# A change to a kernel

A Trainium2 kernel in raw Bass. Each change is traced through the code before it is run; then its result is given, and at the end why.

## The inputs

From the reference program:

~~~python
D_MODEL = 1024
BATCH = 1
SEQ = 1024
DEPTH = 1
D_MIX = 2 * D_MODEL
D_SSM = D_MIX // 2
SSM_HEAD_DIM = 64
SSM_HEADS = D_SSM // SSM_HEAD_DIM
SSM_GROUPS = 2
SSM_HEADS_PER_GROUP = SSM_HEADS // SSM_GROUPS
D_STATE = 128
D_CONV = 5
CHUNK = 128
D_XBC = D_SSM + 2 * SSM_GROUPS * D_STATE
D_ATTN = D_MIX - D_SSM
ATTN_HEADS = 8
ATTN_HEAD_DIM = D_ATTN // ATTN_HEADS // 2
ATTN_V_DIM = 2 * ATTN_HEAD_DIM
Q_BLOCK = 128
D_IN_PROJ = D_SSM + D_XBC + 2 * SSM_HEADS + 4 * D_ATTN
ALPHA = (2.0 * DEPTH) ** 0.25
BETA = (8.0 * DEPTH) ** -0.25
LN_EPS = 1e-5
RMS_EPS = 1e-5
_first_inputs = first_inputs
_narrow_inputs = first_inputs
CHUNK_2 = 64
D_MIX_2 = D_MODEL
HEAD_DIM = 64
GROUP_W = D_MIX_2 // 4
A_GROUPS = GROUP_W // HEAD_DIM
A_BLOCK = 128
B_HEADS = GROUP_W // HEAD_DIM
B_PREV_CHUNKS = 8
B_BAND = (B_PREV_CHUNKS + 1) * CHUNK_2
REL_CLIP = 128
C_HEADS = GROUP_W // HEAD_DIM
IDX_HEADS = 8
IDX_DIM = 64
TOPK_MAX = 256
T5_BUCKETS = 32
T5_MAX_DIST = 128
N_MEM = 256
def setup_inputs(seed=0):
    out = dict(first_inputs(seed))
    for name, value in second_inputs(seed + 1).items():
        if name != "x":
            out[name + "_2"] = value
    for name, value in third_inputs(seed + 2).items():
        if name != "x":
            out[name + "_3"] = value
    return out
def setup_inputs(seed=0):
    import zlib
    import numpy as np
    out = dict(_drawn_inputs(seed))
    spreads = {}
    factors = {'sinks_3': 2.82, 'norm_mlp_g_3': 2.714}
    for name, (base, spread) in spreads.items():
        noise = np.random.default_rng([zlib.crc32(name.encode()), seed]).standard_normal(out[name].shape)
        drawn = base * np.exp(spread * noise) if base else spread * noise
        out[name] = __import__('jax').numpy.asarray(drawn.astype(out[name].dtype))
    for name, factor in factors.items():
        out[name] = (out[name] * factor).astype(out[name].dtype)
    return out
~~~

## The kernel

This version passes the check below. Parts that the changes do not touch are left out, as marked.

~~~python
import math
from contextlib import ExitStack
import concourse.bass as bass
from concourse import mybir
P = 128
D = 1024
S = 1024
ST = S // P
KT = D // P
F32 = mybir.dt.float32
F32R = mybir.dt.float32r
ALU = mybir.AluOpType
ACT = mybir.ActivationFunctionType
MASKED = -1e30
TAKEN = -3e38
HEADS = 16
# ... lines 17 to 28 left out
TOPK = 256
IDX_HEADS = 8
# ... lines 31 to 78 left out
class Steps:
    def __init__(self, sem):
        self.sem, self.n = sem, 0
    def mark(self, instruction):
        instruction.then_inc(self.sem, 1)
        self.n += 1
class Transfers:
    def __init__(self, S, name, lanes, order=()):
        self.sems, self.values, self.n = [S[f"{name}{i}"] for i in range(lanes)], [0] * lanes, 0
        self.order = list(order)
        self.at = {x: (self.sems[i % lanes], 16 * (i // lanes + 1)) for i, x in enumerate(self.order)}
# ... lines 90 to 97 left out
        self.at[name] = (self.sems[lane], self.values[lane])
# ... lines 99 to 102 left out
        self.nc, self.prefix, self.at, self.end = nc, prefix, start, end
    def take(self, name, shape, dtype=F32):
        n = 4
        for k in shape[1:]:
            n *= k
        t = self.nc.alloc_sbuf_tensor_at(f"{self.prefix}_{name}", shape, dtype, offset=self.at)
        self.at += (n + 31) // 32 * 32
        assert self.at <= self.end, (self.prefix, name, self.at, self.end)
        return t[tuple(slice(None) for _ in shape)]
    def several(self, name, count, shape, dtype=F32):
        return [self.take(f"{name}{i}", shape, dtype) for i in range(count)]
# ... lines 114 to 150 left out
def norm_stats(K, v, s, src):
    for i in range(src.shape[1] // 512):
        K.vs.mark(v.bn_stats(s[:, 6 * i:6 * i + 6], src[:, i * 512:(i + 1) * 512]))
    v.wait_ge(K.vs.sem, K.vs.n)
    K.vs.mark(v.bn_aggr(s[:, 12:14], s[:, 0:6 * (src.shape[1] // 512)]))
    v.wait_ge(K.vs.sem, K.vs.n)
    return v.tensor_scalar(s[:, 14:15], s[:, 13:14], LN_EPS, None, ALU.add)
def norm_scale(K, v, s, out, src, g, b):
    K.vs.mark(v.reciprocal(s[:, 14:15], s[:, 14:15]))
    K.vs.mark(v.scalar_tensor_tensor(out, src, s[:, 12:13], g, ALU.subtract, ALU.mult))
    v.wait_ge(K.vs.sem, K.vs.n)
    return v.scalar_tensor_tensor(out, out, s[:, 14:15], b, ALU.mult, ALU.add)
def square_stats(K, v, s, junk, src, eps):
    K.vs.mark(v.tensor_tensor_reduce(junk, src, src, 1.0 / src.shape[1], 0.0, ALU.mult, ALU.add, s[:, 0:1]))
    v.wait_ge(K.vs.sem, K.vs.n)
    return v.tensor_scalar(s[:, 1:2], s[:, 0:1], eps, None, ALU.add)
def square_scale(K, v, s, out, src, g):
    K.vs.mark(v.reciprocal(s[:, 1:2], s[:, 1:2]))
    v.wait_ge(K.vs.sem, K.vs.n)
# ... lines 170 to 179 left out
    sp, S, L, dr, m = K.sp, K.S, K.loads, K.dr, K.p1
# ... lines 181 to 211 left out
    a, S, m = K.a, K.S, K.p1
# ... lines 213 to 217 left out
    v, S, m = K.v, K.S, K.p1
    v.wait_ge(S["nw_hi"], item + 1)
    v.tensor_tensor(m.wlo[item % 4], m.stage[item % 2], m.whi[item % 4], ALU.subtract).then_inc(S["nw_lo"], 1)
def dve_norm(K):
    v, S, m = K.v, K.S, K.p1
# ... lines 223 to 232 left out
    def gated(n):
        v.wait_ge(S["nat_act"], n + 1)
        if n == 4 * ST:
            v.wait_ge(*K.loads["subln"])
            K.vs.mark(v.tensor_scalar(m.sub, m.sub, 1.0 - LAM_INIT, None, ALU.mult))
            v.wait_ge(K.vs.sem, K.vs.n)
        tile = m.out[n % 4].rearrange("p (h e) -> p h e", h=4)
        v.tensor_tensor(tile, tile, over(m.sub, 1, 4), ALU.mult).then_inc(S["nat_g"], 1)
    def normed(st):
# ... lines 242 to 249 left out
        v.wait_ge(K.vs.sem, K.vs.n)
# ... lines 251 to 272 left out
    a, S, m = K.a, K.S, K.p1
# ... lines 274 to 296 left out
def pe_norm(K):
    pe, S, m = K.pe, K.S, K.p1
# ... lines 299 to 315 left out
    def turn(st):
# ... lines 317 to 332 left out
    g, S, m = K.g, K.S, K.p1
# ... lines 334 to 353 left out
def norm_over(K, e):
# ... lines 355 to 359 left out
    for name, _, _ in ROW_KINDS:
        e.wait_ge(*K.loads[("row", name)])
# ... lines 362 to 395 left out
    sp, S, L, dr, m = K.sp, K.S, K.loads, K.dr, K.p2
# ... lines 397 to 413 left out
def pe_conv(K):
    pe, S, m = K.pe, K.S, K.p2
# ... lines 416 to 422 left out
    for r in range(14):
        turn = r - 2
        if r == 13:
            pe_quarters(K, QK_FIRST)
        if turn >= 0 and CONV_TILES[turn] < 10:
# ... lines 428 to 431 left out
            elif n == 5:
                pe.wait_ge(S["steps"], 1)
# ... lines 434 to 438 left out
            pe.wait_ge(S["conv_silu"], turn + 1)
# ... lines 440 to 458 left out
def act_conv(K):
    a, S, m = K.a, K.S, K.p2
# ... lines 461 to 469 left out
    for r in range(14):
        turn, silu = r - 2, r - 1
# ... lines 472 to 498 left out
        if r == 2:
            a.wait_ge(S["dt_v"], 1)
            K.as_.mark(a.activation(u, K.spare, ACT.Abs))
            a.wait_ge(K.as_.sem, K.as_.n)
# ... lines 503 to 506 left out
        if r == 8:
            a.wait_ge(S["cum_sub"], 1)
            a.activation(K.carry, K.bank[7][:, 0:256].rearrange("p (s n) -> p s n", s=ST), ACT.Exp).then_inc(S["steps"], 1)
            a.activation(K.to_end, K.to_end, ACT.Exp).then_inc(S["steps"], 1)
            a.activation(K.from_start, K.cum, ACT.Exp).then_inc(S["steps"], 1)
def dve_conv(K):
    v, S, vs, m = K.v, K.S, K.vs, K.p2
    def then(instruction):
        vs.mark(instruction)
        v.wait_ge(vs.sem, vs.n)
# ... lines 517 to 523 left out
    v.wait_ge(vs.sem, vs.n)
# ... lines 525 to 545 left out
    steps = time_steps()
    v.wait_ge(*K.loads["conv_w"])
    for r in range(12):
# ... lines 549 to 579 left out
        if r == 9:
            v.wait_ge(S["steps"], 2)
# ... lines 582 to 584 left out
    g, S, m = K.g, K.S, K.p2
# ... lines 586 to 603 left out
        at = []
# ... lines 605 to 613 left out
    pe, S = K.pe, K.S
# ... lines 615 to 626 left out
    a, S, qk = K.a, K.S, K.p3.qk
# ... lines 628 to 637 left out
    v, S = K.v, K.S
# ... lines 639 to 652 left out
    sp, S, L, m = K.sp, K.S, K.loads, K.p3
# ... lines 654 to 700 left out
def pe_turned(K, c):
    pe, S, m = K.pe, K.S, K.p3
    pe.wait_ge(S["sc_misc"], K.misc_order.index(("turn", c)))
# ... lines 704 to 708 left out
    pe, S, m = K.pe, K.S, K.p3
# ... lines 710 to 784 left out
def misc_order():
    order = []
# ... lines 787 to 795 left out
    a, S, m = K.a, K.S, K.p3
# ... lines 797 to 850 left out
def pool_scan(K):
    g, S, m = K.g, K.S, K.p3
# ... lines 853 to 889 left out
    for c in range(ST + 1):
# ... lines 891 to 900 left out
        for done in range(c - 1, c) if 0 < c < ST - 1 else range(ST - 2, ST) if c == ST else ():
            g.wait_ge(S["sc_misc"], K.misc_order.index(("turn", done)) + 1)
            K.stores.start(g, ("y", done), K.yT_dram[0:KT, :, done * P:(done + 1) * P].rearrange("k p s -> p k s"), m.outT if done < ST - 1 else m.E)
def lambda_dots(K):
    v, S, lq = K.v, K.S, K.p4.lq
# ... lines 906 to 909 left out
def lambda_sum(K):
# ... lines 911 to 913 left out
    v.wait_ge(K.vs.sem, K.vs.n)
    K.vs.mark(v.tensor_scalar(lam[:, 2:3], lam[:, 2:3], -LAM_INIT, None, ALU.add))
def dve_scan(K):
    v, S, vs, m = K.v, K.S, K.vs, K.p3
    conv_over(K, v)
    def then(instruction):
        vs.mark(instruction)
        v.wait_ge(vs.sem, vs.n)
# ... lines 922 to 944 left out
    def matrix(c, gr):
        v.wait_ge(S["sc_exp"], 2 * c + gr + 1)
        v.wait_ge(vs.sem, vs.n)
# ... lines 948 to 958 left out
    def gated(c):
# ... lines 960 to 966 left out
        v.wait_ge(vs.sem, vs.n)
# ... lines 968 to 972 left out
    v.wait_ge(vs.sem, vs.n)
# ... lines 974 to 997 left out
    for c in range(ST + 1):
# ... lines 999 to 1004 left out
        if 0 < c < ST:
# ... lines 1006 to 1008 left out
            else:
                v.wait_ge(S["sc_m"], K.misc_order.index(("turn", c - 2)) + 1)
# ... lines 1011 to 1033 left out
    S = K.S
# ... lines 1035 to 1044 left out
    sp, S, L, dr, m = K.sp, K.S, K.loads, K.dr, K.p4
# ... lines 1046 to 1082 left out
    pe, S, m = K.pe, K.S, K.p4
# ... lines 1084 to 1134 left out
def act_att(K):
    a, S, m = K.a, K.S, K.p4
    for r in range(UNITS + 6):
        u = r - 4
        if 0 <= u < UNITS:
# ... lines 1140 to 1142 left out
            a.activation(m.junk, K.bank[u % 2][:, 0:P], ACT.Square, accum_out=K.stat[u % 12][:, 7:8]).then_inc(S["att_sq"], 1)
# ... lines 1144 to 1150 left out
        if r < UNITS:
            s = K.stat[r % 12]
            for i, mp in enumerate((m.map0[r % 3], m.map1[r % 2])):
                a.wait_ge(S["att_shift"], 2 * r + i + 1)
                a.activation(mp, mp, ACT.Exp, bias=s[:, i:i + 1], scale=-1.0, accum_out=s[:, 2 + i:3 + i]).then_inc(S["att_exp"], 1)
# ... lines 1156 to 1163 left out
def dve_att(K):
    v, S, vs, m = K.v, K.S, K.vs, K.p4
    def then(instruction):
        vs.mark(instruction)
        v.wait_ge(vs.sem, vs.n)
# ... lines 1169 to 1213 left out
    g, S, m = K.g, K.S, K.p4
# ... lines 1215 to 1227 left out
    S = K.S
# ... lines 1229 to 1235 left out
    sp, S, L, m = K.sp, K.S, K.loads, K.p5
# ... lines 1237 to 1249 left out
        for step in range(3):
            act_group_step(K, g, step)
def act_group_step(K, g, step):
    a, S, m = K.a, K.S, K.p5
# ... lines 1254 to 1274 left out
        for step in range(3):
            dve_group_step(K, g, step)
def dve_group_step(K, g, step):
    v, S, m = K.v, K.S, K.p5
# ... lines 1279 to 1295 left out
    sp, S, L, m = K.sp, K.S, K.loads, K.p5
# ... lines 1297 to 1315 left out
    pe, S, m = K.pe, K.S, K.p5
# ... lines 1317 to 1330 left out
def pe_out1(K):
    pe, S, m = K.pe, K.S, K.p5
# ... lines 1333 to 1338 left out
    def turn(n):
# ... lines 1340 to 1360 left out
    for n, kind in TAIL1:
# ... lines 1362 to 1373 left out
    a, S, m = K.a, K.S, K.p5
# ... lines 1375 to 1379 left out
    for n, kind in [(st, "turn") for st in range(4)] + TAIL1:
# ... lines 1381 to 1395 left out
    g, S, m = K.g, K.S, K.p5
# ... lines 1397 to 1404 left out
def dve_out1(K):
    v, S, vs, m = K.v, K.S, K.vs, K.p5
# ... lines 1407 to 1411 left out
    def first(st):
# ... lines 1413 to 1419 left out
        v.wait_ge(vs.sem, vs.n)
        v.wait_ge(S["pj_std"], st + 1)
        v.scalar_tensor_tensor(r, r, s[:, 14:15], m.b, ALU.mult, ALU.add).then_inc(S["pj_r"], 1)
    def second(st):
# ... lines 1424 to 1430 left out
        v.wait_ge(vs.sem, vs.n)
# ... lines 1432 to 1444 left out
        for norm, st in NORMS1.get(g, ()):
# ... lines 1446 to 1449 left out
    v.wait_ge(vs.sem, vs.n)
# ... lines 1451 to 1493 left out
def act_part_y(K, q, out):
    a, S, o = K.a, K.S, K.project["b2p"]
    src, hi, _ = part_y(K, q, out)
    if q == 0 and not out:
        a.wait_ge(S["at_sc"], ALL_UNITS)
# ... lines 1499 to 1507 left out
    v, S = K.v, K.S
# ... lines 1509 to 1512 left out
    a, S, o = K.a, K.S, K.project["b2p"]
# ... lines 1514 to 1519 left out
    v, S, o = K.v, K.S, K.project["b2p"]
# ... lines 1521 to 1524 left out
def dve_both_w(K, c):
    v, S, vs, o = K.v, K.S, K.vs, K.project["b2p"]
    ks = slice(K_ORDER[2 * c], K_ORDER[2 * c] + 2)
    for half in range(2):
        if c == 0:
            v.wait_ge(S["at_sc"], ALL_UNITS)
            v.wait_ge(*K.loads[("b2p", "w", half)])
        vs.mark(v.tensor_copy(o.whi[half][:, ks], o.w[half][:, ks]))
    for half in range(2):
        v.wait_ge(vs.sem, vs.n - 1 + half)
# ... lines 1535 to 1544 left out
    sp, S, L, o = K.sp, K.S, K.loads, K.project[p]
# ... lines 1546 to 1558 left out
def pe_project(K, p):
    pe, S, o = K.pe, K.S, K.project[p]
    for r in range(ST + 2):
        if r < ST:
# ... lines 1563 to 1565 left out
            elif r == 0:
                pe.wait_ge(S["at_shift"], ALL_UNITS)
# ... lines 1568 to 1586 left out
        if st >= 0:
            if st == 0:
                pe.wait_ge(S["at_gate"], ALL_UNITS // 4)
# ... lines 1590 to 1597 left out
def dve_project(K, p):
    v, S, vs, o = K.v, K.S, K.vs, K.project[p]
# ... lines 1600 to 1602 left out
    for r in range(ST + 1):
# ... lines 1604 to 1632 left out
        if r < ST:
# ... lines 1634 to 1640 left out
            if o.bias is not None:
# ... lines 1642 to 1644 left out
                v.wait_ge(vs.sem, vs.n)
def act_project(K, p):
    a, S, o = K.a, K.S, K.project[p]
# ... lines 1648 to 1666 left out
    g, S, o = K.g, K.S, K.project[p]
# ... lines 1668 to 1677 left out
class Part:
    pass
# ... lines 1680 to 1687 left out
    sp, S, L, dr, m = K.sp, K.S, K.loads, K.dr, K.p1
# ... lines 1689 to 1694 left out
    pe, S = K.pe, K.S
# ... lines 1696 to 1703 left out
def act_rows(K, i):
    a, S = K.a, K.S
    name, n, x, w, _ = row_pieces(K)[i]
    a.wait_ge(S["rows_mm"], i + 1)
    a.activation(K.p1.rows[name][0:n, x:x + w], K.bank[6 + i % 2][0:n, 0:w], ACT.Copy).then_inc(S["rows_out"], 1)
def sp_rows_out(K):
    sp, S, L = K.sp, K.S, K.loads
# ... lines 1711 to 1713 left out
    for name, _, _ in ROW_KINDS:
        sp.wait_ge(*L[("row", name)])
# ... lines 1716 to 1719 left out
    sp, S, L, m = K.sp, K.S, K.loads, K.p2
# ... lines 1721 to 1723 left out
    pe, S, m = K.pe, K.S, K.p2
# ... lines 1725 to 1739 left out
    a, S, m = K.a, K.S, K.p2
# ... lines 1741 to 1747 left out
    v, S, m = K.v, K.S, K.p2
# ... lines 1749 to 1751 left out
    sp, S, L, m = K.sp, K.S, K.loads, K.p2
# ... lines 1753 to 1775 left out
def plan_two():
# ... lines 1777 to 1780 left out
    due = []
# ... lines 1782 to 1786 left out
        for at, event in list(due):
# ... lines 1788 to 1812 left out
    kind, i = ITEMS2[m]
    if kind in ("ik", "iq"):
        for to in range(2):
            e.wait_ge(*K.stores[("stack", m, was, to)])
    elif kind in ("u", "z"):
# ... lines 1818 to 1832 left out
    kind, i = ITEMS2[n]
# ... lines 1834 to 1864 left out
    at, out = 0, {}
# ... lines 1866 to 1874 left out
    pe, S, m = K.pe, K.S, K.t2
# ... lines 1876 to 1895 left out
    a, S = K.a, K.S
    n, half = HALVES2[x]
    kind, i = ITEMS2[n]
# ... lines 1899 to 1912 left out
    a.activation(row2(K, n, 0, kind in PARTED)[0:w, ss], bank[0:w], func, bias=bias, scale=scale).then_inc(S["p1_act"], 1)
# ... lines 1914 to 1916 left out
    v, S = K.v, K.S
# ... lines 1918 to 1925 left out
    g, S = K.g, K.S
# ... lines 1927 to 1933 left out
    sp, S, L, dr, m = K.sp, K.S, K.loads, K.dr, K.t2
# ... lines 1935 to 1938 left out
    for kk in range(2):
# ... lines 1940 to 1955 left out
def pe_two(K):
    pe, S, m = K.pe, K.S, K.t2
# ... lines 1958 to 1962 left out
    for event in PLAN2:
# ... lines 1964 to 1980 left out
        else:
# ... lines 1982 to 1984 left out
            if event[0] == "iw":
                pe.wait_ge(S["p1_act"], HALF_AT[(0, 1)] + 1)
                for st in range(ST):
                    last = pe.transpose(K.bank[6][:, st * IDX_HEADS:(st + 1) * IDX_HEADS], m.iwT[HD:HD + IDX_HEADS, st * P:(st + 1) * P], K.eye[HD:HD + IDX_HEADS, HD:HD + IDX_HEADS])
# ... lines 1989 to 1992 left out
            else:
                kk = event[1]
                pe.wait_ge(S["sgu_vn"], ST)
                pe.wait_ge(S["sgu_ws"], 1)
                for st in range(ST):
                    for r in range(2):
                        gr = 2 * kk + r
                        last = pe.matmul(K.pair[3][r * HD:(r + 1) * HD, st * P:(st + 1) * P], m.vn[:, st, gr * HD:(gr + 1) * HD], m.wsT[:, gr], start=True, stop=True)
            last.then_inc(S["p1_turned"], 1)
def act_two(K):
    a, S, m = K.a, K.S, K.t2
    for x in range(FIRST2, 2 * FIRST2):
        act_half(K, x)
    for event in PLAN2:
# ... lines 2007 to 2015 left out
        elif event[0] in ("iw", "t"):
            a.wait_ge(S["p1_turned"], misc2(K, event) + 1)
            if event[0] == "iw":
                a.activation(K.iw.rearrange("p s h -> p (s h)"), K.bank[6][:, 0:ST * IDX_HEADS], ACT.Copy, scale=(IDX_HEADS * HD) ** -0.5).then_inc(S["p1_read"], 1)
            elif event[1] == "v":
                i = event[2]
                a.activation(m.vn[:, :, i * P:(i + 1) * P], by_k(K.pair[3]), ACT.Copy).then_inc(S["p1_read"], 1)
# ... lines 2023 to 2026 left out
def sgu_norm(K):
    v, S, vs, m = K.v, K.S, K.vs, K.t2
    v.wait_ge(S["p1_read"], misc2(K, ("t", "v", 1)) + 1)
    for st in range(ST):
        vs.mark(v.bn_stats(m.stats[:, st, 0:6], m.vn[:, st]))
        v.wait_ge(vs.sem, vs.n)
        vs.mark(v.bn_aggr(m.stats[:, st, 6:8], m.stats[:, st, 0:6]))
        if st % 4 == 3:
            yield
    v.wait_ge(vs.sem, vs.n)
    v.tensor_scalar(m.rstd, m.stats[:, :, 7], LN_EPS, None, ALU.add).then_inc(S["sgu_var"], 1)
    for name in ("sgu_g", "sgu_b"):
        v.wait_ge(*K.loads[name])
    v.wait_ge(S["sgu_std"], 1)
    for st in range(ST):
        vs.mark(v.scalar_tensor_tensor(m.vn[:, st], m.vn[:, st], m.stats[:, st, 6:7], m.g, ALU.subtract, ALU.mult))
        v.wait_ge(vs.sem, vs.n)
# ... lines 2044 to 2084 stand in the diff
            if part:
                if HALVES2[x] == (ITEM_AT[("u", 0)], 1):
                    v.wait_ge(*K.loads["sgu_ws"])
# ... lines 2088 to 2094 stand in the diff
            width = (t + 1) * P
            r, wcol, sel = m.relu[n % 3][:, 0:width], K.iw[:, t, h:h + 1], K.sel[t]
# ... lines 2097 to 2103 stand in the diff
                v.wait_ge(S["ix_add"], n)
                v.scalar_tensor_tensor(sel, r, wcol, sel, ALU.mult, ALU.add).then_inc(S["ix_add"], 1)
# ... lines 2106 to 2112 stand in the diff
                pass
            for r in range(2):
# ... lines 2115 to 2120 stand in the diff
                n = ITEM_AT[(kind, kk)]
                v.wait_ge(S["p1_act"], HALF_AT[(n, 1)] + 1)
                v.tensor_tensor(y, y, row2(K, n, 0, False), ALU.mult).then_inc(S["sg_used"], 1)
                v.wait_ge(S["sg_used"], 2 * kk + (1 if kind == "u" else 2))
def pool_two_first(K):
    g, S, m = K.g, K.S, K.t2
    project_one_over(K, g)
# ... lines 2128 to 2140 left out
def pool_two(K):
    g, S, m = K.g, K.S, K.t2
    pool_two_first(K)
    for event in PLAN2:
# ... lines 2145 to 2167 left out
        elif event[0] == "mix":
            kk = event[1]
            g.wait_ge(S["sg_used"], 2 * kk + 2)
            K.stores.start(g, ("b2y", kk), K.yT2_dram[kk], m.mixed[kk])
def store_order_two():
    order = [("stack", n, part, to) for n in range(FIRST2) for part in range(2) for to in range(2)]
    for event in PLAN2:
        if event[0] == "q" and event[2]:
            n, half = HALVES2[event[1]]
            kind, _ = ITEMS2[n]
            if half and kind in PASSED and kind not in ("bv", "dv"):
                order += [("pass", n, part) for part in range(PASSED[kind])]
        elif event[0] == "t" and event[1] != "v":
            order.append(("pass", ITEM_AT[event[1:]], 1))
        elif event[0] == "mix":
            order.append(("b2y", event[1]))
    return order
# ... lines 2185 to 2189 left out
A_UNITS = 4 * ST
ALL_UNITS = 3 * A_UNITS
def attention_queries(K, A, heads=range(4)):
# ... lines 2193 to 2198 left out
def attention_keys(K, A, heads=range(4)):
# ... lines 2200 to 2227 left out
    sp, S, L = K.sp, K.S, K.loads
# ... lines 2229 to 2244 left out
def stage_of(K, u):
    return (K.m_band, K.m_mem, K.m_dsa)[u // A_UNITS], u % A_UNITS % 4, u % A_UNITS // 4
def pe_attend(K):
    pe, S, C = K.pe, K.S, K.attend
    pe.wait_ge(S["p1_act"], len(HALVES2))
    pe.wait_ge(S["p1_read"], len(MISC2))
    for r in range(ALL_UNITS + 4):
        u = r
        if u < ALL_UNITS:
            A, h, t = stage_of(K, u)
# ... lines 2255 to 2269 left out
        if 0 <= u < ALL_UNITS:
# ... lines 2271 to 2277 left out
        if u >= 0:
            A, h, t = stage_of(K, u)
# ... lines 2280 to 2286 left out
            products(pe, out, [(val, C.turned[u % 3][:, i]) for i, val in enumerate(A.vals(h, t))]).then_inc(S["at_av"], 1)
def act_attend(K):
    a, S, C = K.a, K.S, K.attend
    for r in range(ALL_UNITS + 3):
        u = r - 1
        if 0 <= u < ALL_UNITS:
# ... lines 2293 to 2296 left out
        if u < ALL_UNITS:
            a.wait_ge(S["at_shift"], u + 1)
            e, s = C.maps[u % 4][:, 0:C.widths[u]], K.stat[u % 12]
            a.activation(e, e, ACT.Exp, bias=s[:, 0:1], scale=-1.0, accum_out=s[:, 1:2]).then_inc(S["at_exp"], 1)
# ... lines 2301 to 2307 left out
        if r == ALL_UNITS:
            act_part_y(K, 0, False)
def dve_attend(K, top):
    v, S, vs, C = K.v, K.S, K.vs, K.attend
    def row_free(i):
        n, part = USES2[-RING2:][i]
        if ITEMS2[n][0] in ("bv", "dv") and part == 0:
# ... lines 2315 to 2328 stand in the diff
            width = C.widths[u]
            e, s = C.maps[u % 4][:, 0:width], K.stat[u % 12]
            bias, bank = A.bias(h, t), bank_span(K, C.score_banks[u][0], width)
            if t == 0 and bias is not None:
                v.wait_ge(*K.loads[(A.kind, "table", h)])
                tab, x = A.table[:, h], (BAND if A.kind == "b" else S_LEN)
                if A.kind == "b":
                    vs.mark(v.memset(tab[HD:P, 0:HD], MASKED))
                v.memset(tab[0:HD, x - HD:x], MASKED).then_inc(S["at_edge"], 1)
                v.wait_ge(S["at_edge"], h + 1 if A.kind == "b" else 4 + h + 1)
                v.wait_ge(vs.sem, vs.n)
            if A.sel and t in K.sel:
# ... lines 2341 to 2348 left out
            if bias is None:
                v.tensor_scalar(e, bank, -1.0, 3e38, ALU.mult, ALU.min, accum_out=s[:, 0:1]).then_inc(S["at_shift"], 1)
# ... lines 2351 to 2353 left out
        if u >= 0 and u % 4 == 3:
            A, h, t = stage_of(K, u)
# ... lines 2356 to 2364 left out
        if r == ALL_UNITS:
# ... lines 2366 to 2368 left out
def pool_attend(K):
    g, S, C = K.g, K.S, K.attend
    def mask(n):
        if not 0 <= n < 4 * len(K.sel):
            return
        A, t, h = K.m_dsa, 2 + n // 4, n % 4
        if h == 0:
            g.wait_ge(S["chosen"], t - 1)
# ... lines 2377 to 2382 left out
        g.tensor_tensor(C.mask[n % 2][:, 0:(t + 1) * P], A.bias(h, t), K.sel[t], ALU.add).then_inc(S["at_mask"], 1)
    g.wait_ge(S["half"], 2)
    for u in range(ALL_UNITS):
        if u < ALL_UNITS:
# ... lines 2387 to 2390 left out
        if u in (A_UNITS + 4, 2 * A_UNITS + 4):
            A = stage_of(K, u - 5)[0]
# ... lines 2393 to 2395 left out
def attend_over(K, e):
    e.wait_ge(K.S["at_gate"], ALL_UNITS // 4)
    e.wait_ge(K.S["at_copied"], ALL_UNITS)
    e.wait_ge(K.S["at_scaled"], ALL_UNITS)
def rota(sizes, lo, hi):
    at, before, out = 0, {}, []
    for i, n in enumerate(sizes):
# ... lines 2403 to 2405 left out
        prior = [before[b] for b in range(bank, bank + n) if b in before]
        out.append((bank, max(prior) if prior else None))
# ... lines 2408 to 2412 left out
def some(steps, n):
    for _ in range(n):
        next(steps, None)
# ... lines 2416 to 2418 left out
def tap_steps(K):
    v, S, vs, m = K.v, K.S, K.vs, K.m3
    for i in range(4):
        for part in range(1 if i else 2):
# ... lines 2423 to 2429 left out
            vs.mark(v.tensor_scalar(acc, m.pad[i][:, x0:x1], m.convw[:, i, 0:1], m.convb[:, i:i + 1], ALU.mult, ALU.add))
            yield
            for j in range(1, CONV3):
                v.wait_ge(vs.sem, vs.n)
# ... lines 2434 to 2440 left out
    sp, S, L, dr, m = K.sp, K.S, K.loads, K.dr, K.m3
# ... lines 2442 to 2463 left out
    pe, S, m = K.pe, K.S, K.m3
# ... lines 2465 to 2483 left out
def act_gate(K):
    a, S, m = K.a, K.S, K.m3
# ... lines 2486 to 2489 left out
    for i in range(4):
# ... lines 2491 to 2494 left out
        for h in (2 * i, 2 * i + 1):
# ... lines 2496 to 2498 left out
            a.activation(m.row, K.bank[4 + h % 4][:, 0:WIN_LEN], ACT.Copy).then_inc(S["win_copied"], 1)
def pool_gate(K):
    g, S, m = K.g, K.S, K.m3
# ... lines 2502 to 2504 left out
    for h in range(NH):
        scratch = K.win_dram[h]
# ... lines 2507 to 2511 left out
    v, S, vs, m = K.v, K.S, K.vs, K.m3
# ... lines 2513 to 2536 left out
    pe, S, m = K.pe, K.S, K.m3
# ... lines 2538 to 2558 left out
    a, S, m = K.a, K.S, K.m3
# ... lines 2560 to 2581 left out
def dve_qkv3(K, taps):
    v, S, vs, m = K.v, K.S, K.vs, K.m3
    def then(instruction):
        vs.mark(instruction)
        v.wait_ge(vs.sem, vs.n)
# ... lines 2587 to 2613 left out
    pe, S, m, n = K.pe, K.S, K.m3, mix_number(st)
# ... lines 2615 to 2618 left out
    pe, S, m = K.pe, K.S, K.m3
# ... lines 2620 to 2655 left out
    a, S, m, n = K.a, K.S, K.m3, mix_number(st)
# ... lines 2657 to 2687 left out
def act_window(K):
    a, S, m = K.a, K.S, K.m3
    N = ST * NH
    for r in range(N + 3):
# ... lines 2692 to 2703 left out
        if u < N:
            h, st, n, _ = window(u)
            s, e = K.stat[(2 * st) % 12], m.maps[u % 4][:, 0:n * P]
            a.wait_ge(*S.at("wn_shift", u + 1))
            a.activation(e, e, ACT.Exp, bias=s[:, h:h + 1], scale=-1.0, accum_out=s[:, 8 + h:9 + h]).then_inc(S["wn_exp"], 1)
# ... lines 2709 to 2719 left out
def power(K, x):
    return K.g.tensor_tensor(x, x, K.half.to_broadcast([P, x.shape[1]]), ALU.pow)
def pool_window(K):
    g, S = K.g, K.S
    for r in range(ST * NH):
        u = r - 6
        if u >= 0 and u % NH == NH - 1:
            st = u // NH
            g.wait_ge(*S.at("wn_ms", st + 1))
            power(K, K.stat[(2 * st + 1) % 12][:, 1:2]).then_inc(S["wn_root"], 1)
        i = norm3_tile(r, 3)
        if i is not None:
            g.wait_ge(*S.at("n3_ms", i + 1))
            power(K, K.m3n.rs0[:, i:i + 1]).then_inc(S["n3_root"], 1)
def window_scaled(K, st):
    v, S, m = K.v, K.S, K.m3
# ... lines 2736 to 2739 left out
    v, S, m = K.v, K.S, K.m3
# ... lines 2741 to 2748 left out
def dve_window(K, taps):
    v, S, vs, m, c = K.v, K.S, K.vs, K.m3, K.m3n
    N = ST * NH
    def then(instruction):
        vs.mark(instruction)
        v.wait_ge(vs.sem, vs.n)
    v.wait_ge(S["g3_small"], 3)
    v.wait_ge(*K.loads["attn_g"])
    for r in range(N + 1):
# ... lines 2758 to 2761 left out
        if u < N:
            h, st, n, _ = window(u)
# ... lines 2764 to 2798 left out
    sp, S, L, n, m = K.sp, K.S, K.loads, K.m3n, K.m4
# ... lines 2800 to 2813 left out
    pe, S, n, m = K.pe, K.S, K.m3n, K.m4
# ... lines 2815 to 2846 left out
    pe, S, m = K.pe, K.S, K.m4
# ... lines 2848 to 2851 left out
def act_out3(K):
    a, S, n, m = K.a, K.S, K.m3n, K.m4
# ... lines 2854 to 2856 left out
    def mixed(st):
# ... lines 2858 to 2877 left out
def pool_out3(K):
    g, S, n = K.g, K.S, K.m3n
    for st in range(3):
        g.wait_ge(*S.at("n3_ms", ST + st + 1))
        power(K, n.rs[:, st:st + 1]).then_inc(S["n3_root"], 1)
        if st == 0:
            g.wait_ge(*S.at("wn_ms", ST))
            power(K, K.stat[(2 * ST - 1) % 12][:, 1:2]).then_inc(S["wn_root"], 1)
    for r in range(ST):
        if r + 3 < ST:
            g.wait_ge(*S.at("n3_ms", ST + r + 4))
            power(K, n.rs[:, r + 3:r + 4]).then_inc(S["n3_root"], 1)
        g.wait_ge(*S.at("o3_ms", r + 1))
        power(K, K.stat[r][:, 1:2]).then_inc(S["o3_root"], 1)
def dve_out3(K):
    v, S, vs, n, m = K.v, K.S, K.vs, K.m3n, K.m4
    def then(instruction):
        vs.mark(instruction)
        v.wait_ge(vs.sem, vs.n)
# ... lines 2897 to 2904 left out
    def mixed(st):
# ... lines 2906 to 2962 left out
    kind, fb, i = K.mlp_uses[n - 4]
    return K.S.at("ml_relu", FB * fb + i + 1) if kind == "up" else K.S.at("ml_acc", ST * fb + i + 1)
def item_source(K, n):
    kind, fb = ITEMS[n]
# ... lines 2967 to 2977 left out
    sp, S, L, m = K.sp, K.S, K.loads, K.m5
# ... lines 2979 to 2985 left out
    pe, S, m = K.pe, K.S, K.m5
    for n, (kind, fb) in enumerate(ITEMS):
# ... lines 2988 to 3023 left out
    e, S = (K.a if hi else K.v), K.S
# ... lines 3025 to 3039 left out
    a, S, m = K.a, K.S, K.m5
    a.wait_ge(*S.at("o3_lo", ST))
    for n, (kind, fb) in enumerate(ITEMS):
# ... lines 3043 to 3059 left out
    v, S, m = K.v, K.S, K.m5
    v.wait_ge(*S.at("o3_lo", ST))
    for n, (kind, fb) in enumerate(ITEMS):
# ... lines 3063 to 3087 left out
SLOT_BYTES = 4 * KT * 512
HT_BYTES = 4 * KT * S_LEN
FIXED0, TOP = 16640, 229248
def block_one_memory(nc, K):
    dram = lambda name, shape, dtype=F32: nc.dram_tensor(name, shape, dtype).ap()
    K.h_dram, K.xs_dram, K.yb_dram = dram("h_spill", (S_LEN, D)), dram("x_spill", (ST, P, D)), dram("y_backward", (ST, P, D))
    K.nat_dram = {w: dram(f"{w}_spill", (ST, P, D)) for w in "zvg"}
    K.qk_dram, K.yT_dram = dram("qk_spill", (2 * A_HEADS, 2, P, S_LEN)), dram("yT_spill", (2 * KT, P, S_LEN))
    top = Space(nc, "b1", K.slots0, TOP)
    K.hThi, K.hTlo = top.take("hThi", [P, KT, S_LEN], F32R), top.take("hTlo", [P, KT, S_LEN], F32R)
    narrow0 = top.at
    a, m = Space(nc, "b1ln", narrow0, TOP), Part()
    K.p1 = m
# ... lines 3101 to 3108 left out
    K.row_dram = {name: dram(f"{name}_row", (n, length)) for name, n, length in ROW_KINDS}
    K.wide_dram = {name: dram(f"{name}_wide", (n, P, length)) for name, n, length in ROW_KINDS}
    a = Space(nc, "b1item", narrow0, TOP)
    K.it_stage, K.it_hi, K.it_lo = a.several("stage", 2, [P, KT, P]), a.several("hi", 2, [P, KT, P], F32R), a.several("lo", 2, [P, KT, P], F32R)
    rest0 = a.at
    a, m = Space(nc, "b1ssm", rest0, TOP), Part()
    K.p2 = m
    K.BT, K.CT, K.B = a.take("BT", [P, GROUPS, S_LEN]), a.take("CT", [P, GROUPS, S_LEN]), a.take("B", [P, ST, GROUPS * STATE])
    steps0 = a.at
    steps = [a.take(n, [P, ST, 2 * HEADS]) for n in ("dt", "dtA", "cum", "to_end", "from_start", "carry", "dt_end", "spare")]
    K.dt, K.dtA, K.cum, K.to_end, K.from_start, K.carry, K.dt_end, K.spare = steps
    K.dtA_hi, K.dtA_lo = (Space(nc, "b1dtA", steps0 + i * 4 * ST * 2 * HEADS, TOP).take(n, [P, ST, 2 * HEADS], F32R) for i, n in ((2, "hi"), (3, "lo")))
    K.bias32, K.A32, K.Dsk = a.take("bias32", [P, 32]), a.take("A32", [P, 32]), a.take("Dsk", [P, HEADS])
# ... lines 3122 to 3130 left out
    work, m = Space(nc, "b1scan", a.at, TOP), Part()
# ... lines 3132 to 3140 left out
    a, m = Space(nc, "b1att", K.slots0, rest0), Part()
# ... lines 3142 to 3150 left out
    a, m = Space(nc, "b1out", late0, TOP), Part()
# ... lines 3152 to 3160 left out
def block_two_memory(nc, K):
    dram = lambda name, shape: nc.dram_tensor(name, shape, F32).ap()
    K.yT2_dram = dram("yT2_spill", (KT, P, S_LEN))
    K.pass_dram = {kind: dram(f"{kind}_spill", (ST, P, GW) if kind in ("bv", "dv") else (2, n, P, S_LEN)) for kind, n in PASSED.items()}
    late0 = TOP - 72 * 1024
    a = Space(nc, "b2h", K.area0, late0)
    K.h2hi, K.h2lo = a.take("hi", [P, KT, S_LEN], F32R), a.take("lo", [P, KT, S_LEN], F32R)
    m = K.t2 = Part()
    m.stage, m.hi, m.lo = a.take("stage", [P, KT, P]), a.several("whi", 2, [P, KT, P], F32R), a.several("wlo", 2, [P, KT, P], F32R)
    K.bcol, K.bcol8 = a.take("bcol", [P, len(ITEMS2)]), a.take("bcol8", [P, len(ITEMS2)])
    a = Space(nc, "b2late", late0, TOP)
# ... lines 3172 to 3181 stand in the diff
    m.hi_x, m.lo_x = a.several("hi", 3, [P, KT, P], F32R), a.several("lo", 3, [P, KT, P], F32R)
    ring0 = a.at
    m.ring = Space(nc, "b2ring", ring0, TOP).several("row", RING2, [P, S_LEN])
    a = Space(nc, "b2ringr", ring0, TOP)
    ring_r = a.several("row", RING2, [P, S_LEN], F32R)
    m.iwT, m.wsT = a.take("iwT", [P, S_LEN]), a.take("wsT", [P, 4, P])
    m.ring_r = ring_r + spare
    a = Space(nc, "b2idx", K.slots0, K.area0)
    m.iq, m.ik = a.several("iq", IDX_HEADS, [P, S_LEN], F32R), a.several("ik", 2, [P, S_LEN], F32R)
    m.mixed = [mixed0, a.take("mixed1", [P, S_LEN])]
    m.bs, m.g, m.b = a.take("bs", [P, 2, P]), a.take("g", [P, GW]), a.take("b", [P, GW])
    def stage(kind, order, k0, last):
        A = Part()
        A.kind, A.u0, A.k0, A.last_k0, A.sel = kind, order * A_UNITS, k0, last, {}
        return A
    def queries(a, A):
        A.q, A.k = a.several(A.kind + "q", 4, [P, S_LEN], F32R), a.several(A.kind + "k", 4, [P, 2, 256 if A.kind == "m" else S_LEN], F32R)
# ... lines 3199 to 3202 left out
    band.table = Space(nc, "b2btab", mid0, mid0 + 12 * 1024).take("table", [P, 4, BAND])
# ... lines 3204 to 3210 left out
    C = K.attend = Part()
# ... lines 3212 to 3216 left out
    C.outT = Space(nc, "b2outT", mid0 + 12 * 1024, ring0).take("outT", [P, 2, S_LEN])
# ... lines 3218 to 3228 left out
    dsa.sel = K.sel
# ... lines 3230 to 3233 left out
    o = K.project["b2p"] = Part()
    o.n0, o.yT_dram, o.hT, o.w_dram, o.h_dram = ST, K.yT2_dram, K.hT, K.dr["w_out_2"][0], K.b2in_dram
    a = Space(nc, "b2out", mem0, mid0)
    o.w, o.wlo = a.several("w", 2, [P, KT, 512]), Space(nc, "b2outl", mem0, mid0).several("w", 2, [P, KT, 512], F32R)
# ... lines 3238 to 3240 left out
    c = Space(nc, "b2out2", mid0 + 20 * 1024, TOP)
    o.r, o.h2 = c.several("r", 3, [P, D]), c.several("h2", 2, [P, D])
    o.y, o.ylo = [], []
    for q, at in enumerate((mid0, mid0 + 4 * EARLY_K * 2 * P, a.at, c.at)):
        o.y.append(Space(nc, "b2outq", at, TOP).take(f"y{q}", [P, EARLY_K, 2 * P]))
        o.ylo.append(Space(nc, "b2outq", at, TOP).take(f"ylo{q}", [P, EARLY_K, 2 * P], F32R))
    assert a.at + 4 * EARLY_K * 2 * P <= mid0 and c.at + 4 * EARLY_K * 2 * P <= TOP
    o.out_lo = Space(nc, "b2outT", mid0 + 12 * 1024, ring0).take("low", [P, 2, S_LEN], F32R)
# ... lines 3249 to 3251 left out
def block_three_memory(nc, K):
    keep, m = Space(nc, "b3keep", K.area1, TOP), Part()
# ... lines 3254 to 3267 left out
    m.row = spare.take("toe", [P, WIN_LEN])
# ... lines 3269 to 3271 left out
    K.win_dram = [nc.dram_tensor(f"win{h}", (P, WIN_LEN), F32).ap() for h in range(NH)]
    out_at, acc_at = TOP - 2 * HT_BYTES, K.area1 + HT_BYTES
    o = K.m4 = Part()
# ... lines 3275 to 3282 left out
    n, early, late = Part(), Space(nc, "b3norm", keep.at, out_at), Space(nc, "b3norm2", keep.at, out_at)
# ... lines 3284 to 3295 left out
    w.act.append((b.take("acthi2", [P, FB, S_LEN], F32R), b.take("actlo2", [P, FB, S_LEN], F32R)))
    w.tmp = Space(nc, "b3mlp", keep.at, out_at).several("relu", 3, [P, S_LEN])
    slots = Space(nc, "b3mlpw", K.area0 - 3 * SLOT_BYTES, K.area0)
    w.stage = slots.several("stage", 2, [P, 2 * S_LEN])
    parts = slots.several("part", 4, [P, 2 * S_LEN], F32R)
# ... lines 3301 to 3305 left out
def store_order():
    order = []
    for st in range(ST):
        order += [("h", st - 1)] * (st > 0) + [("nat", st - 3)] * (st >= 3)
    order += [("h", ST - 1)] + [("nat", n) for n in range(ST - 3, NAT_N)]
    order += [("xs", tile) for tile in range(8)]
    order += [("yb", ch) for ch in range(ST - 1, -1, -1)] + [("y", ch) for ch in range(ST)]
    order += [("ya", half) for half in range(2 * A_HEADS)] + [("b1p", st) for st in range(ST)]
    order += store_order_two() + [("b2y", k) for k in (2, 3, 6, 7)] + [("b2p", st) for st in range(ST)]
    for h in range(NH):
        order += [("win", h), ("win_in", h)]
    return order + [("out", st) for st in range(ST)]
# ... lines 3318 to 3366 left out
    act_qkv3(K)
    act_window(K)
    act_out3(K)
    act_mlp(K)
def vector_program(K):
    dve_norm(K)
    dve_conv(K)
# ... lines 3374 to 3380 stand in the diff
    taps = tap_steps(K)
    dve_gate(K, taps)
    dve_qkv3(K, taps)
    dve_window(K, taps)
    dve_out3(K)
    dve_mlp(K)
def program(nc, dram, out):
    with ExitStack() as ctx:
        K = Part()
# ... lines 3390 to 3405 left out
        K.project, K.m5 = {}, Part()
# ... lines 3407 to 3414 left out
def column_layouts(np, arrays):
# ... lines 3416 to 3419 left out
    if "b_in_2" in arrays:
        b = arrays["b_in_2"][0]
        laid["b_in_2_cols"] = np.zeros((P, len(ITEMS2)), np.float32)
        for n, (kind, i) in enumerate(ITEMS2):
            laid["b_in_2_cols"][0:rows_of(n), n] = b[COLS2[kind] + i * P:COLS2[kind] + i * P + rows_of(n)]
        laid["a_ws_2_turned"] = np.ascontiguousarray(arrays.pop("a_ws_2")[0].transpose(2, 0, 1))
        laid["b_rel_2_turned"] = np.ascontiguousarray(arrays.pop("b_rel_2")[0].T)
    return laid | {f"{name}_cols": cols(arrays.pop(name)) for name in COLUMNS if name in arrays}
COLUMNS = ("ssm_norm_g", "conv_w", "conv_b", "conv_w_3", "conv_b_3")
def kernel(**inputs):
# ... lines 3430 to 3433 left out
    arrays = {name: np.ascontiguousarray(a) for name, a in inputs.items()}
    arrays.update(column_layouts(np, arrays))
    arrays.update(shape_constants(np))
    dram = {name: nc.dram_tensor(f"in_{name}", a.shape, F32, kind="ExternalInput").ap() for name, a in arrays.items()}
    out = nc.dram_tensor("out", (1, S, D), F32, kind="ExternalOutput").ap()
    program(nc, dram, out)
    ran = run_bass_kernel_spmd(nc, [{f"in_{name}": a for name, a in arrays.items()}], core_ids=[0])
    return ran.results[0]["out"]
~~~

## The check

Each version is built for the chip and then run in the instruction-level simulator with its race detector on. The run must end, and the outputs must be finite and agree with the reference within bounds. A version can fail by a data race, a semaphore race, a deadlock, NaN or inf, wrong values, a read of memory that it has not written, or a refusal by the build. The simulator fills memory that was never written with NaN and refuses most reads of bytes that still belong to an earlier tile.

## Change 1, to the kernel above

~~~diff
--- before.py
+++ after.py
@@ -2044,41 +2044,135 @@
         v.scalar_tensor_tensor(m.vn[:, st], m.vn[:, st], m.rstd[:, st:st + 1], m.b, ALU.mult, ALU.add).then_inc(S["sgu_vn"], 1)
         if st % 2:
             yield
-class TopK:
+KEY_GROUPS = ((2, 3, 4), (5, 6, 7))
+EXPONENTS = tuple(2.0 ** n for n in (64, 32, 16, 8, 4, 2, 1))
+FRACTION, LEAST = 23, 2.0 ** -126
+class Bisected:
     def __init__(self, K):
-        self.K, self.steps = K, self.run()
-        self.cost = [2 * (t + 1) * P / 960 + 0.2 for t in range(2, ST) for _ in range(TOPK // 8 + 1)]
-        self.credit = 0.0
+        self.K, self.at = K, {}
+        self.scored, self.credit, self.scratch = ST, 0.0, None
+        self.steps = self.run()
+        self.due = next(self.steps, None)
+    def mark(self, i, instruction):
+        self.K.vs.mark(instruction)
+        self.at[i] = self.K.vs.n
+    def ready(self, i):
+        self.K.v.wait_ge(self.K.vs.sem, self.at[i])
+    def count(self, i, t, threshold, op=ALU.is_ge):
+        k = self.K.kth[i]
+        self.mark(i, self.K.v.tensor_scalar(self.scratch[0][:, 0:(t + 1) * P], self.K.sel[t], threshold, 0.0, op, ALU.add, accum_out=k.n))
+    def powers(self):
+        v, vs, pw = self.K.v, self.K.vs, self.K.halves
+        vs.mark(v.memset(pw[:, 0:1], 0.5))
+        n = 1
+        while n < FRACTION + 1:
+            m = min(n, FRACTION + 1 - n)
+            v.wait_ge(vs.sem, vs.n)
+            vs.mark(v.tensor_scalar(pw[:, n:n + m], pw[:, 0:m], 0.5 ** n, None, ALU.mult))
+            n += m
     def run(self):
         K = self.K
         v, S, vs = K.v, K.S, K.vs
-        for t, view in K.sel.items():
-            v.wait_ge(S["sel"], t - 1)
-            for i in range(TOPK // 8):
-                top = K.tops[i % 2]
-                vs.mark(v.max(top, view))
-                v.wait_ge(vs.sem, vs.n)
-                vs.mark(v.match_replace(view, top, view, TAKEN))
-                v.wait_ge(vs.sem, vs.n)
-                yield
-            v.tensor_scalar(view, view, TAKEN, MASKED, ALU.not_equal, ALU.mult).then_inc(S["chosen"], 1)
-            K.chosen[t] = t
-            yield
-    def step(self):
-        next(self.steps, None)
-        if self.cost:
-            self.cost.pop(0)
-    def pump(self, us, scored):
+        yield (KEY_GROUPS[0][-1], 2.0)
+        self.powers()
+        for group in KEY_GROUPS:
+            slots = list(enumerate(group))
+            weigh = lambda t: (group[-1], (t + 1) * P / 960 + 0.4)
+            v.wait_ge(S["sel"], group[-1] - 1)
+            for i, t in slots:
+                yield weigh(t)
+                self.count(i, t, 0.0)
+            yield (group[-1], 1.5)
+            for i, t in slots:
+                k = K.kth[i]
+                self.ready(i)
+                self.mark(i, v.tensor_scalar(k.u, k.n, float(TOPK), None, ALU.is_ge))
+            for i, t in slots:
+                k, w = K.kth[i], (t + 1) * P
+                self.ready(i)
+                vs.mark(v.tensor_scalar(k.sign, k.u, 2.0, -1.0, ALU.mult, ALU.add))
+                self.mark(i, v.tensor_scalar(k.rank, k.u, 2.0 * TOPK - 1 - w, w - TOPK + 1.0, ALU.mult, ALU.add))
+            for i, t in slots:
+                self.ready(i)
+                self.mark(i, v.tensor_scalar(K.sel[t], K.sel[t], K.kth[i].sign, None, ALU.mult))
+            for n, f in enumerate(EXPONENTS + (None,)):
+                for i, t in slots:
+                    yield weigh(t)
+                    self.ready(i)
+                    self.count(i, t, K.kth[i].bound if n else 1.0)
+                for i, t in slots:
+                    k = K.kth[i]
+                    self.ready(i)
+                    self.mark(i, v.tensor_scalar(k.u, k.n, k.rank, f - 1.0 / f if f else 0.5, ALU.is_ge, ALU.mult))
+                for i, t in slots:
+                    k = K.kth[i]
+                    self.ready(i)
+                    if n == 0:
+                        self.mark(i, v.tensor_scalar(k.bound, k.u, 1.0 / f, None, ALU.add))
+                    else:
+                        self.mark(i, v.scalar_tensor_tensor(k.bound, k.u, 1.0 / f if f else 0.5, k.bound, ALU.add, ALU.mult))
+            for i, t in slots:
+                k = K.kth[i]
+                self.ready(i)
+                self.mark(i, v.scalar_tensor_tensor(k.power, k.bound, LEAST, k.bound, ALU.is_ge, ALU.mult))
+            for i, t in slots:
+                k = K.kth[i]
+                self.ready(i)
+                vs.mark(v.tensor_scalar(k.steps, K.halves, k.power, None, ALU.mult))
+                self.mark(i, v.tensor_scalar(k.bound, k.power, 1.5, None, ALU.mult))
+            for n in range(FRACTION):
+                for i, t in slots:
+                    yield weigh(t)
+                    self.ready(i)
+                    self.count(i, t, K.kth[i].bound)
+                for i, t in slots:
+                    k = K.kth[i]
+                    self.ready(i)
+                    self.mark(i, v.tensor_scalar(k.u, k.n, k.rank, -0.5 if n < FRACTION - 1 else -1.0, ALU.is_ge, ALU.add))
+                for i, t in slots:
+                    k = K.kth[i]
+                    self.ready(i)
+                    self.mark(i, v.scalar_tensor_tensor(k.bound, k.u, k.steps[:, n:n + 1], k.bound, ALU.mult, ALU.add))
+            for i, t in slots:
+                yield (group[-1], 8.0 * (t + 1) / ST)
+                self.choose(i, t)
+    def choose(self, i, t):
+        K = self.K
+        v, S, k, x = K.v, K.S, K.kth[i], K.sel[t]
+        other, order = (buffer[:, 0:(t + 1) * P] for buffer in self.scratch)
+        self.ready(i)
+        vs = K.vs
+        vs.mark(v.tensor_scalar(k.bound, k.bound, k.sign, None, ALU.mult))
+        self.mark(i, v.tensor_scalar(x, x, k.sign, None, ALU.mult))
+        self.ready(i)
+        self.count(i, t, k.bound, ALU.is_gt)
+        self.ready(i)
+        vs.mark(v.tensor_scalar(k.left, k.n, -1.0, float(TOPK), ALU.mult, ALU.add))
+        self.mark(i, v.tensor_scalar(other, x, k.bound, MASKED, ALU.is_le, ALU.mult))
+        self.ready(i)
+        self.mark(i, v.tensor_scalar(x, x, k.bound, None, ALU.is_equal))
+        self.ready(i)
+        self.mark(i, v.tensor_tensor_scan(order, x, x, 0.0, ALU.add, ALU.max))
+        self.ready(i)
+        self.mark(i, v.scalar_tensor_tensor(x, order, k.left, x, ALU.is_le, ALU.mult))
+        self.ready(i)
+        v.scalar_tensor_tensor(x, x, -MASKED, other, ALU.mult, ALU.add).then_inc(S["chosen"], 1)
+        v.wait_ge(S["chosen"], t - 1)
+    def pump(self, us):
         self.credit += us
-        while self.cost and self.credit >= self.cost[0] and ST - 1 - (len(self.cost) - 1) // (TOPK // 8 + 1) <= scored:
-            self.credit -= self.cost[0]
-            self.step()
+        while self.scratch and self.due and self.due[0] <= self.scored and self.credit >= self.due[1]:
+            self.credit -= self.due[1]
+            self.due = next(self.steps, None)
         self.credit = min(self.credit, 4.0)
+    def drain(self):
+        while self.due:
+            self.due = next(self.steps, None)
 def dve_two(K, top):
     v, S, vs, m = K.v, K.S, K.vs, K.t2
     for x in range(FIRST2, 2 * FIRST2):
         dve_half(K, x)
-    norm, scored = iter(()), 0
+    norm = iter(())
+    top.scored, top.scratch = 0, m.mixed
     for event in PLAN2:
         if event[0] == "q":
             x, part = event[1:]
@@ -2088,7 +2182,7 @@
                     v.memset(m.wsT[HD:P, :, 0:HD], 0.0).then_inc(S["sgu_ws"], 1)
                     norm = sgu_norm(K)
             next(norm, None)
-            top.pump(1.9 if scored < ST - 1 else 2.3, scored)
+            top.pump(2.2 if top.scored < ST - 1 else 2.9)
         elif event[0] == "s":
             n = event[1]
             t, h = IDX_UNITS[n]
@@ -2097,7 +2191,6 @@
             if n == 0:
                 v.wait_ge(S["p1_read"], misc2(K, ("iw",)) + 1)
             v.wait_ge(S["ix_relu"], n + 1)
-            top.credit -= 0.4
             if h == 0:
                 v.tensor_scalar(sel, r, wcol, None, ALU.mult).then_inc(S["ix_add"], 1)
             else:
@@ -2106,7 +2199,7 @@
             if h == IDX_HEADS - 1:
                 v.wait_ge(S["ix_add"], n + 1)
                 v.memset(sel[0:HD, width - HD:width], MASKED).then_inc(S["sel"], 1)
-                scored = t
+                top.scored = t
         elif event[0] == "mix":
             kk = event[1]
             for _ in norm:
@@ -2115,6 +2208,7 @@
                 v.wait_ge(*K.loads[("sgu_bs", kk, r)])
             v.wait_ge(S["p1_turned"], misc2(K, event) + 1)
             y = m.mixed[kk]
+            top.scratch = [m.vn[:, 4 * i:4 * i + 4].rearrange("p s n -> p (s n)") for i in range(2)] if kk else None
             v.tensor_tensor(y.rearrange("p (n s) -> p n s", s=P), K.pair[3].rearrange("p (n s) -> p n s", s=P), over(m.bs[:, kk], 1, ST), ALU.add).then_inc(S["p1_read"], 1)
             v.wait_ge(S["p1_read"], misc2(K, event) + 1)
             for kind in ("u", "z"):
@@ -2315,14 +2409,8 @@
             v.wait_ge(S["p1_turned"], misc2(K, ("t",) + ITEMS2[n]) + 1)
         else:
             v.wait_ge(*K.stores[("pass", n, part)])
+    top.drain()
     for r in range(ALL_UNITS + 6):
-        u = r
-        if u < ALL_UNITS:
-            A, h, t = stage_of(K, u)
-            if A.sel and h == 0:
-                while t in K.sel and t not in K.chosen:
-                    top.step()
-            top.pump({"b": 1.2, "m": 1.2, "d": 1.8}[A.kind], ST - 1)
         u = r
         if u < ALL_UNITS:
             A, h, t = stage_of(K, u)
@@ -3172,10 +3260,15 @@
     K.sel = {t: a.take(f"sel{t}", [P, (t + 1) * P]) for t in range(2, ST)}
     more = Space(nc, "b2more", late0, a.at)
     spare = more.several("row", SPARE2, [P, S_LEN], F32R)
-    K.iw, K.tops = a.take("iw", [P, ST, IDX_HEADS]), a.several("top", 2, [P, 8])
+    K.iw, K.kth = a.take("iw", [P, ST, IDX_HEADS]), []
+    for i in range(3):
+        k, row = Part(), a.take(f"kth{i}", [P, 32])
+        k.n, k.bound, k.u, k.sign, k.rank, k.left, k.power = (row[:, j:j + 1] for j in range(7))
+        k.steps = row[:, 8:8 + FRACTION + 1]
+        K.kth.append(k)
+    K.halves = a.take("halves", [P, FRACTION + 1])
     m.stats, m.rstd = a.take("stats", [P, ST, 8]), a.take("rstd", [P, ST])
-    K.chosen = {}
-    mid0 = a.at
+    mid0 = -(-a.at // 512) * 512
     a = Space(nc, "b2mid", mid0, mid0 + 24 * 1024)
     m.relu, m.vn, mixed0 = a.several("relu", 3, [P, S_LEN]), a.take("vn", [P, ST, GW]), a.take("mixed0", [P, S_LEN])
     a = Space(nc, "b2x", mid0, mid0 + 24 * 1024)
@@ -3374,7 +3467,7 @@
     dve_scan(K)
     dve_att(K)
     dve_out1(K)
-    top = TopK(K)
+    top = Bisected(K)
     dve_two(K, top)
     dve_attend(K, top)
     dve_project(K, "b2p")
~~~

### Trace

1. The diff, hunk by hunk.
 - `TopK` gives way to `Bisected`. It touches `K.sel[t]`, `K.kth[i]`, `K.halves`, `self.scratch`, and semaphores `K.vs`, `sel` and `chosen`.
 - `dve_two` sets `top.scored, top.scratch = 0, m.mixed`, pumps 2.2 or 2.9, and drops a credit line.
 - The mix event sets scratch to None for kk=0 and to two halves of `m.vn` for kk=1.
 - `dve_attend` replaces its interleaved steps with `top.drain()`.
 - Memory: `K.tops` and `K.chosen` go, `K.kth` (3 rows of 32) and `K.halves` (24) come, and `mid0` is rounded up to 512.

2. Space, in bytes. late0 = 229248 − 73728 = 155520. The `sel` tiles hold 33·128·4 = 16896. Before, iw 256, tops 64, stats 256 and rstd 32 brought the sum to 17504. Now iw 256, kth 384, halves 96, stats 256 and rstd 32 bring it to 17920, so `a.at` = 173440 and mid0 = 173568. The `b2x` space takes 6·4096 = 24576, so if ring0 is `a.at` there, ring0 = 198144, leaving 31104. The `b2ringr` space needs 4096·RING2 + 4096 + 2048. RING2 = 7 would need 34816, which exceeded even the old 31648, so RING2 ≤ 6 and the need is at most 30720. It fits by 384.

3. Does the search find the right value? First count: `is_ge 0.0`, then `ALU.add` with accum_out. The attention line `ALU.mult, ALU.min, accum_out` uses the second op as the reduction, so `add` counts. u = (n ≥ 256). For u=1, sign = 1 and rank = 512−1−w+w−256+1 = 256. For u=0, sign = −1 and rank = w−255, the rank of the same element in −x. For t=2, w=384 and at most 64 columns are masked, so 320 remain and the 256th is a real score.

4. Exponent rounds. n=0 has f=2^64: bound becomes 2^64 or 2^-64, since f − 1/f rounds to f and adding 1/f keeps f. A middle trip, f=4: 3.75+0.25 = 4, else 0.25. f=2 gives 2 or 0.5. All exponents are then odd, between −127 and 127. The None round multiplies by 1 or 0.5, which leaves the power of two at or below the kth magnitude. No overflow occurs, and subnormal bounds go to 0 through `LEAST`.

5. Fraction rounds. `powers` runs n=1,2,4,8 and then 16 with m=8, giving 0.5^1 to 0.5^24, with a wait before each read. bound = 1.5p. n=0 moves by ±0.25p, n=21 by ±p·2^-23, and n=22 adds 0 or −p·2^-23. Each value is exact in fp32, so the final bound is the largest float with enough elements at or above it: the kth element itself.

6. `choose`. Signs are undone exactly. left = 256 − count(x > bound). other is 0 above the bound and −1e30 otherwise. x becomes the tie flag, and the scan (x+state) max x is the running tie count. Ties with order ≤ left give 1e30 − 1e30 = 0. The result is 0 or MASKED, as in the removed code, earliest ties first.

7. Are the reads after writes on the Vector queue ordered? The Trainium skill's VectorE page says the DRAIN does not make a same-engine read after write safe. Each `k.u`, `k.bound` and count is followed by `self.ready(i)`, which waits for that slot's latest mark. `k.sign` is marked just before `k.rank`, and the wait on rank's later count covers it. The same holds for `k.steps` before `k.bound`, `k.bound` before x, and left before other. The last scan inputs wait too.

8. Three counts in a row write `scratch[0]` with no wait between. Is that a race? Nobody reads these values, only accum_out, and `other` is written after `ready`. The PSUM page of the Trainium skill says the VectorE queue is strict FIFO, but no page states a rule for two unread writes landing in order. The overwrite of `mixed[0]` by the mix line has the same form. A small doubt stays.

9. Can scratch hit live data? Until mix 0 it is `m.mixed`, which no printed line writes before its own mix event. At mix 0 scratch is None, so the pump stops and the later `b2y` store reads untouched bytes. At mix 1 it becomes `vn[:, 0:4]` and `vn[:, 4:8]`, 4·256 = 1024 columns each. PE's reads of `m.vn` for kk=1 are behind `v.wait_ge(S["p1_turned"], ...)`, issued before any later pump. mixed0 overlays `lo_x`. The first count waits `sel` ≥ 3, and those scores follow from the first projections, though the exact use of `lo_x` is left out.

10. Drain after `dve_two`: scratch is vn, at mid0+12K to mid0+20K. `C.outT` sits at exactly mid0+12K for 8 KiB. The gate step for u%4==3 stands in the Vector loop after `top.drain()`. Its writing lines are left out, but they follow on the same queue if Vector writes outT. `band.table` lies within mid0 to mid0+12K, the relu tiles, not vn.

11. Self-wait: `v.wait_ge(S["sel"], group[-1] - 1)` stands before the group's first yield, so after the last `choose` of group 0 the wait for `sel` ≥ 6 is emitted in that same resume, without the `due[0] <= self.scored` gate. `sel` is raised by Vector's own memset. Can this come before t=7 is scored? If so, Vector waits for itself.

12. The cost of group 0: one round is 12·128/960 + 1.2 = 2.8, and 1+8+23 = 32 rounds give 89.6. With 2.0, 1.5 and 12 for the chooses the sum is about 105. After t=4, 24 score units remain (3·8). At 2.2 per "q" event and one unit per event the credit is about 53, and even 1.75 events per unit gives about 92. The gap between the mixes runs no steps, and the cap of 4.0 discards surplus. PLAN2 is left out, so this rests on its density, but the figures fall short of 105.

13. Removed waits: the `while t in K.sel and t not in K.chosen` steps are covered by the full drain before the loop. `chosen` still rises once per t in order 2 to 7, matching `g.wait_ge(S["chosen"], t - 1)` and the wait at the end of `choose`. Drain waits only on `vs`, `sel` and `chosen`, all Vector's own and all issued by then, so it cannot hang on another engine.

14. Operands: [P,1] fp32 pointers with immediates, all in SBUF, starting at partition 0. The held/hang clause for two inputs in different quadrants does not arise. K.halves and the kth columns are written before first read (step 5, step 7); `k.n` is first written by count 0.

15. Weighing: arithmetic, ordering and space close. The open risks are the ungated `sel` wait of step 11, which needs more pumping before t=7 than the counts suggest, and the unread overlapping writes of step 8. The riskiest new access is the count into vn after mix 1, closed by the `p1_turned` wait. The forecast is a pass, with deadlock the likeliest failure.

Verdict before the run: it passes the check (chance of passing: 77 in 100).

### Result

The version failed with a data race.

~~~text
RaceCondition: Single-core race (core 0)
WRITE(b2mid_mixed0_246) without proper synchronization with prior op WRITE(b2mid_mixed0_246) which is DVE instruction #1343, but this WRITE is only synchronized with DVE instructions through #1341.
Prior Instruction I-25234 : DVE TensorScalarPtr wait:S[sel]>=3 out=[dt.float32@b2mid_mixed0_246_set:[[1024, 128], [1, 384]], dt.float32@b2late_kth0_236_set:[[32, 128], [1, 1]]] in=[dt.float32@b2late_sel2_225_set:[[384, 128], [1, 384]], 0, 0] op0=AluOpType.is_ge reverse0=False op1=AluOpType.add reverse1=False apply_transpose=False is_tensor_scalar_addr=False is_scalar_tensor_tensor=False is_tensor_tensor_scan=False negate_second_output=False  update:S[vector_step]++1
Current Instruction I-25235 : DVE TensorScalarPtr out=[dt.float32@b2mid_mixed0_246_set:[[1024, 128], [1, 512]], dt.float32@b2late_kth1_237_set:[[32, 128], [1, 1]]] in=[dt.float32@b2late_sel3_226_set:[[512, 128], [1, 512]], 0, 0] op0=AluOpType.is_ge reverse0=False op1=AluOpType.add reverse1=False apply_transpose=False is_tensor_scalar_addr=False is_scalar_tensor_tensor=False is_tensor_tensor_scan=False negate_second_output=False  update:S[vector_step]++1
~~~

## Why change 1 failed

Another version passed the same check. Against the failing version (the hunks that bear on the fault; 2 others are left out):

~~~diff
--- before.py
+++ after.py
@@ -2049,7 +2049,7 @@
 FRACTION, LEAST = 23, 2.0 ** -126
 class Bisected:
     def __init__(self, K):
-        self.K, self.at = K, {}
+        self.K, self.at, self.held, self.turn = K, {}, {}, 0
         self.scored, self.credit, self.scratch = ST, 0.0, None
         self.steps = self.run()
         self.due = next(self.steps, None)
@@ -2059,8 +2059,12 @@
     def ready(self, i):
         self.K.v.wait_ge(self.K.vs.sem, self.at[i])
     def count(self, i, t, threshold, op=ALU.is_ge):
-        k = self.K.kth[i]
-        self.mark(i, self.K.v.tensor_scalar(self.scratch[0][:, 0:(t + 1) * P], self.K.sel[t], threshold, 0.0, op, ALU.add, accum_out=k.n))
+        k, b = self.K.kth[i], self.turn % 2
+        self.turn += 1
+        if b in self.held:
+            self.K.v.wait_ge(self.K.vs.sem, self.held[b])
+        self.mark(i, self.K.v.tensor_scalar(self.scratch[b][:, 0:(t + 1) * P], self.K.sel[t], threshold, 0.0, op, ALU.add, accum_out=k.n))
+        self.held[b] = self.at[i]
     def powers(self):
         v, vs, pw = self.K.v, self.K.vs, self.K.halves
         vs.mark(v.memset(pw[:, 0:1], 0.5))
@@ -2140,8 +2144,8 @@
         K = self.K
         v, S, k, x = K.v, K.S, K.kth[i], K.sel[t]
         other, order = (buffer[:, 0:(t + 1) * P] for buffer in self.scratch)
-        self.ready(i)
         vs = K.vs
+        v.wait_ge(vs.sem, vs.n)
         vs.mark(v.tensor_scalar(k.bound, k.bound, k.sign, None, ALU.mult))
         self.mark(i, v.tensor_scalar(x, x, k.sign, None, ALU.mult))
         self.ready(i)
@@ -2208,6 +2212,7 @@
                 v.wait_ge(*K.loads[("sgu_bs", kk, r)])
             v.wait_ge(S["p1_turned"], misc2(K, event) + 1)
             y = m.mixed[kk]
+            v.wait_ge(vs.sem, vs.n)
             top.scratch = [m.vn[:, 4 * i:4 * i + 4].rearrange("p s n -> p (s n)") for i in range(2)] if kk else None
             v.tensor_tensor(y.rearrange("p (n s) -> p n s", s=P), K.pair[3].rearrange("p (n s) -> p n s", s=P), over(m.bs[:, kk], 1, ST), ALU.add).then_inc(S["p1_read"], 1)
             v.wait_ge(S["p1_read"], misc2(K, event) + 1)
~~~

`run` issues `self.count(i, t, 0.0)` for t = 2, 3 and 4 with no wait between. Each count sends its elementwise result, which nothing wants, to `self.scratch[0]`, here `m.mixed[0]`. I-25234 writes 384 columns of `mixed0` (t=2); I-25235 writes 512 (t=3), covering those bytes. Their inputs (`sel2`, `sel3`) and accum_out targets (`kth0`, `kth1`) are different tiles, so the pair collides in `mixed0` alone. Later rounds repeat it: `self.ready(1)` waits for slot 1's bound update, which precedes slot 0's count.

The rule comes from the message: a second Vector write to the same bytes needs a wait or an explicit drain that covers the first, even though both are on one engine.

The repair's `count` alternates two buffers and waits `self.held[b]`, the mark of the last count into that buffer. That orders every such pair, a cure. The added `v.wait_ge(vs.sem, vs.n)` in the mix event covers another pair that no other printed wait is sure to order, the last count against the write of `y` into `mixed[0]`; the wait in `choose` replaces a `self.ready(i)` that already came after the last round's counts, so it is not what cures the reported pair.

For the reported pair only the checker objects: no instruction reads the counts' output there, and `choose` fills `other` after `ready`. For the `y` pair the Trainium skill states strict FIFO but no landing order of two writes, so a chip's outcome is unclear; not run.

The trace in hindsight. Step 8 reached the exact lines, "Three counts in a row write `scratch[0]` with no wait between", then left "A small doubt stays" because nobody reads the bytes. It assumed a checker of races excuses unread output. The check names a data race as a failure, and step 8 had already found two writes that no wait and no page orders; that should have led the ranking.

Step 15's "Arithmetic, ordering and space close" contradicts step 8, and ranks deadlock above the race. Step 9 closed mix 0 with "the later `b2y` store reads untouched bytes", though the `p1_turned` wait does not order `y`'s write after the last count: PE raises `p1_turned` without a wait that covers that count, as step 8 had half seen. The repair adds a wait there.

No printed line of the repair changes step 11's ungated `sel` wait, and that version did not hang. The sums in steps 2 and 12 recount correctly.

To carry over. When several Vector instructions with accum_out share one throwaway output buffer, check that a wait covers the previous write before the next; unread output still counts as a write to the race detector.
